# A change to a kernel

A Trainium2 kernel in raw Bass for eight cores. Each change is traced through the code before it is run; then its result is given, and at the end why.

## The inputs

From the reference program:

~~~python
D_MODEL = 1024
BATCH = 8
SEQ = 2048
DEPTH = 4
DEC_BATCH = 128
DEC_SEQ = 4
PAST_LEN = 16384
D_MIX = D_MODEL
D_POOL = D_MIX // 4
POOL_WINDOWS = (2, 4, 8, 16)
POOL_GROUPS = len(POOL_WINDOWS)
POOL_GC = D_POOL // POOL_GROUPS
POOL_PAST = max(POOL_WINDOWS) - 1
D_SCONV = (D_MIX - D_POOL) // 2
D_CCONV = D_MIX - D_POOL - D_SCONV
SCONV_K = 3
CCONV_K = 31
FFN_K = 3
D_FF = ((8 * D_MODEL // 3 + 127) // 128) * 128
D_IN = D_POOL + 3 * D_SCONV + 2 * D_CCONV
EPS = 1e-6
def setup_inputs(seed: int = 0) -> dict:
    key = jax.random.key(seed)
    ks = iter(jax.random.split(key, 32))
    def nrm(shape, s):
        return jax.random.normal(next(ks), shape, jnp.float32) * s
    return {
        "x_prompt": nrm((BATCH, SEQ, D_MODEL), 1.0),
        "x_sample": nrm((DEC_BATCH, DEC_SEQ, D_MODEL), 1.0),
        "c_prompt": nrm((BATCH, D_MODEL), 1.0),
        "c_sample": nrm((DEC_BATCH, D_MODEL), 1.0),
        "state_pool": nrm((DEPTH, DEC_BATCH, POOL_PAST, D_POOL), 1.0),
        "state_sconv": nrm((DEPTH, DEC_BATCH, SCONV_K - 1, D_SCONV), 1.0),
        "state_cconv": nrm((DEPTH, DEC_BATCH, CCONV_K - 1, D_CCONV), 0.5),
        "state_ffn": nrm((DEPTH, DEC_BATCH, FFN_K - 1, 2 * D_FF), 1.0),
        "w_ada": nrm((DEPTH, D_MODEL, 6 * D_MODEL), 0.5 * D_MODEL ** -0.5),
        "b_ada": nrm((DEPTH, 6 * D_MODEL), 0.01),
        "g_mix_pre": 1.0 + nrm((DEPTH, D_MODEL), 0.05),
        "g_mix_post": 1.0 + nrm((DEPTH, D_MODEL), 0.05),
        "g_ffn_pre": 1.0 + nrm((DEPTH, D_MODEL), 0.05),
        "g_ffn_post": 1.0 + nrm((DEPTH, D_MODEL), 0.05),
        "w_in": nrm((DEPTH, D_MODEL, D_IN), D_MODEL ** -0.5),
        "pool_w": nrm((DEPTH, POOL_GROUPS, POOL_GC, POOL_GC), POOL_GC ** -0.5),
        "pool_scale": 1.0 + nrm((DEPTH, D_POOL), 0.1),
        "sconv_w": nrm((DEPTH, SCONV_K, D_SCONV), SCONV_K ** -0.5),
        "cconv_w": nrm((DEPTH, CCONV_K, D_CCONV), CCONV_K ** -0.5),
        "cconv_b": nrm((DEPTH, D_CCONV), 0.01),
        "cln_g": 1.0 + nrm((DEPTH, D_CCONV), 0.05),
        "cln_b": nrm((DEPTH, D_CCONV), 0.01),
        "w_out": nrm((DEPTH, D_MIX, D_MODEL), D_MIX ** -0.5),
        "w_up": nrm((DEPTH, D_MODEL, 2 * D_FF), D_MODEL ** -0.5),
        "ffn_conv_w": nrm((DEPTH, FFN_K, 2 * D_FF), FFN_K ** -0.5),
        "w_down": nrm((DEPTH, D_FF, D_MODEL), D_FF ** -0.5),
    }
~~~

## The kernel

This version passes the check below. Parts that the changes do not touch are left out, as marked.

~~~python
import numpy as np
import concourse.bass as bass
import concourse.mybir as mybir
from concourse.bass_utils import run_bass_kernel_spmd
F32 = mybir.dt.float32
BF16 = mybir.dt.bfloat16
AF = mybir.ActivationFunctionType
ALU = mybir.AluOpType
NCORES = 8
D = 1024
KC = 8
DEPTH = 4
SEQ = 2048
NS = 64
DP, DS, DC, DFF = 256, 384, 384, 2816
DIN = 2176
NFC = 44
NPAIR = 22
EPS = 1e-6
NPC = 512
NPIECE = SEQ // NPC
NCOL = NPC + NS
HP, HS, HC, HF = 15, 2, 30, 2
RPW = NPC + 28
OT_P, OT_S = 0, 2 * (HP + NS)
OT_C = OT_S + 3 * (HS + 32)
OT_F = OT_C + 3 * (HC + NS)
NOT = OT_F + NFC * (HF + 32)
PO = {}
_o = 0
for _n, _r in (("b_ada", 48), ("g_mix_pre", 8), ("g_mix_post", 8), ("g_ffn_pre", 8), ("g_ffn_post", 8),
               ("pool_scale", 2), ("sconv_w", 9), ("cconv_w", 96), ("cconv_b", 3), ("cln_g", 3),
               ("cln_b", 3), ("ffn_conv_w", 132)):
    PO[_n] = _o
    _o += _r
NPT = _o
# ... lines 37 to 43 stand in the diff
    return NPC if seg == "p" else NS
class Done:
    def __init__(self, nc, name, known, step=1):
        self.sem, self.name, self.step, self.known = nc.alloc_semaphore(name), name, step, known
        self.value, self.made = 0, {}
    def inc(self, key):
        self.value += self.step
        self.made[key] = self.value
        return self.sem
    def at(self, key):
        if self.known is None:
            return self.made.get(key, self.step)
        return self.known[self.name][key]
class Queue:
    def __init__(self, engine):
        self.engine, self.past = engine, {}
    def wait_ge(self, done, key):
        v = done.at(key)
        if self.past.get(done.name, 0) < v:
            self.engine.wait_ge(done.sem, v)
            self.past[done.name] = v
class Banks:
    def __init__(self, banks):
        self.banks, self.groups, self.of = banks, [], {}
    def take(self, g):
        n = len(self.groups)
        self.of[g] = self.banks[n % len(self.banks)]
        self.groups.append(g)
        return self.of[g], (self.groups[n - len(self.banks)] if n >= len(self.banks) else None)
def program(nc, known):
    def din(name, shape):
        return nc.dram_tensor(name, list(shape), F32, kind="ExternalInput").ap()
    def dout(name, shape):
        return nc.dram_tensor(name, list(shape), F32, kind="ExternalOutput").ap()
    xp_d = din("xp", [NPIECE, 128, KC * NPC])
    xs_d = din("xs", [128, KC * NS])
    cc_d = din("cc", [128, KC * 17])
    stp_d = din("st_pool", [DEPTH, 128, 2 * 16 * HP])
    sts_d = din("st_sconv", [DEPTH, 128, 3 * 16 * HS])
    stc_d = din("st_cconv", [DEPTH, 128, 3 * 16 * (HC + 4)])
    stf_d = din("st_ffn", [DEPTH, 128, NFC * 16 * HF])
    wada_d = din("w_ada", [DEPTH, 16, 128, KC * 384])
    pt_d = din("ptab", [128, DEPTH * NPT])
    win_d = {name: din(f"w_in_{name}", [DEPTH, 128, KC * n]) for name, c0, n in WIN_PARTS}
    pw_d = din("pool_w", [2, 64, DEPTH * 2 * 64])
# ... lines 89 to 94 stand in the diff
    oop_d = dout("o_old_pool", [DEPTH, 128, 2 * 16 * HP])
    ooc_d = dout("o_old_cconv", [DEPTH, 128, 3 * 16 * (HC + 4)])
    nwords = 53100
    arena = nc.alloc_sbuf_tensor("arena", [128, nwords], F32)
    psum = nc.alloc_psum_tensor("psum", [128, 4096], F32)
    top = [0]
    def alloc(words):
        lo = top[0]
        top[0] += words
        assert top[0] <= nwords, top[0]
        return lo
# ... lines 106 to 108 left out
    def new(words, dt=F32):
        return at(alloc(words), words, dt)
# ... lines 111 to 119 left out
    CAT = chunks(hc_lo + KC * NCOL // 2, KC, BF16)
# ... lines 121 to 137 left out
    HALO_S = [new(3 * HS).rearrange("p (c n) -> p c n", c=3) for _ in range(DEPTH)]
    HALO_C = [new(3 * HC // 2, BF16).rearrange("p (c n) -> p c n", c=3) for _ in range(DEPTH)]
    HALO_F = [new(NFC * HF // 2, BF16).rearrange("p (c r) -> p c r", c=NFC) for _ in range(DEPTH)]
    MODT = new(48 * 17).rearrange("p (c s) -> p c s", c=48)
    UPSP = new(2 * 16 * HP).rearrange("p (c b r) -> p c b r", c=2, r=HP)
    ZSP = new(3 * 16 * HS).rearrange("p (c b r) -> p c b r", c=3, r=HS)
    UPS = new(NFC * 16 * HF // 2, BF16).rearrange("p (c b r) -> p c b r", c=NFC, b=16)
    OT = new(NOT)
    TAIL_P = OT[:, OT_P:OT_S].rearrange("p (c n) -> p c n", c=2)
    TAIL_S = OT[:, OT_S:OT_C].rearrange("p (c n) -> p c n", c=3)
    GT = OT[:, OT_C:OT_F].rearrange("p (c n) -> p c n", c=3)
    FST = OT[:, OT_F:NOT].rearrange("p (c n) -> p c n", c=NFC)
    def padded(lo, hist, dt):
# ... lines 151 to 164 stand in the diff
    GATE = [at(vq_lo + i * NCOL, NCOL) for i in range(2)]
    CA = at(vq_lo + 2 * NCOL, NCOL)
    LNM, LNR = new(512), new(512)
    CW = new(96 * 16, BF16).rearrange("p (k n) -> p k n", k=96)
    RP = [new(4 * RPW // 2, BF16).rearrange("p (g n) -> p g n", g=4) for _ in range(3)]
    RPS = [at(hc_lo + i * 2 * 16 * (HC + 4), 2 * 16 * (HC + 4), BF16).rearrange("p (g n) -> p g n", g=4) for i in range(2)]
    m_hi = top[0]
    top[0] = m_lo
    UPB = [padded(alloc((HF + NPC + 16 * (HF + 4)) // 2), HF, BF16) for _ in range(NUPB)]
    ACC = [new(NCOL) for _ in range(NACC)]
    top[0] = max(top[0], m_hi)
    bank = [psum[:, i * 512:(i + 1) * 512] for i in range(8)]
    ring = Banks([bank[i] for i in (0, 1, 2, 3, 4, 6)])
    STAT = {"p": bank[5], "s": bank[7][:, 0:NS]}
    def pcol(l, name, idx):
        o = PO[name] + idx
        return PT[:, l, o:o + 1]
# ... lines 182 to 185 left out
    def by4(ap):
        return ap.rearrange("p (b j) -> p b j", j=4)
    pe_done, act_done, dve_done = Done(nc, "pe_done", known), Done(nc, "act_done", known), Done(nc, "dve_done", known)
    pool_done = Done(nc, "pool_done", known)
    pt_in, cc_in, xs_in = Done(nc, "pt_in", known, 16), Done(nc, "cc_in", known, 16), Done(nc, "xs_in", known, 16)
    x_in = [Done(nc, f"x_in{k}", known, 16) for k in range(KC)]
    y_out = [Done(nc, f"y_out{k}", known, 16) for k in range(KC)]
    ys_out = Done(nc, "ys_out", known, 16)
    stp_in, sts_in, stc_in, stf_in = [Done(nc, name, known, 16) for name in ("stp_in", "sts_in", "stc_in", "stf_in")]
# ... lines 195 to 205 stand in the diff
    wplan = []
    def plan_mod(l, blk):
        wplan.append((("ada", l, blk), wada_d[l, blk], KC, 384, ("mod", l, blk)))
    for blk in range(16):
        plan_mod(0, blk)
    for q in range(NPIECE):
        seg = segs_of(q)[-1]
        for l in range(DEPTH):
            for name, c0, n in WIN_PARTS:
# ... lines 215 to 246 left out
    def pe_program():
        def take(g):
            out, before = ring.take(g)
            if before is not None:
                pe.wait_ge(FREED_BY[before[0]], ("free", before))
            return out
        def wait_weights(key):
            pe.wait_ge(w_in[windex[key] % NWS], key)
        def group(g, seg, nk, lhs, rhs, split=None):
# ... lines 256 to 260 left out
            ins.then_inc(pe_done.inc(g), 1)
        def stat(n, seg, k):
# ... lines 263 to 265 left out
            nc.tensor.matmul(STAT[seg], lhsT=ones_b, rhs=sq_buf((n, seg, k)), start=(k == 0), stop=(k == KC - 1)
                             ).then_inc(pe_done.inc(("st", n, seg, k)), 1)
        def mod_block(l, blk):
# ... lines 269 to 275 left out
            ins.then_inc(pe_done.inc(("mod", l, blk)), 1)
# ... lines 277 to 279 left out
        def out_proj(l, q, sub, nk, src, wname):
            n = (l, q, f"post{sub}")
            for mo in range(KC):
                key = (wname, l, q, mo)
                wait_weights(key)
                wv = wview(key)
                for seg in segs_of(q):
                    split = None
                    if sub == 0 and mo == 0:
                        for c in range(2):
                            pe.wait_ge(act_done, ("cat", l, q, c, seg))
                        for c in range(2, 5):
                            pe.wait_ge(dve_done, ("cat", l, q, c, seg))
                        for c in range(5, 8):
                            pe.wait_ge(act_done, ("cat", l, q, c, seg))
# ... lines 295 to 303 left out
        def mix(l, q):
            segs = segs_of(q)
# ... lines 306 to 308 left out
            def project(name, c, first=False):
                wait_weights((name, l, q))
                wv = wview((name, l, q))
                for seg in segs:
                    split = None
                    if first and seg == "p":
                        wait_h(l, q, 0, range(4))
                        split = (4, lambda: wait_h(l, q, 0, range(4, KC)))
                    if first and seg == "s":
# ... lines 318 to 331 stand in the diff
                    if seg == "p":
                        pe.wait_ge(rp_in[c], ("rp", l, q, c))
                    else:
                        pe.wait_ge(rps_in[c % 2], ("rps", l, c))
                    out = take(("cv", l, q, c, seg))
                    for i in range(8):
                        for g in range(4):
                            if seg == "p":
                                rhs = RP[c][:, g, 4 * i:4 * i + NPC]
# ... lines 341 to 344 left out
                    ins.then_inc(pe_done.inc(("cv", l, q, c, seg)), 1)
# ... lines 346 to 358 left out
        def ffn(l, q):
            segs = segs_of(q)
# ... lines 361 to 385 left out
    def act_program():
        def run(out, in_, func, **kw):
            return nc.scalar.activation(out=out, in_=in_, func=func, **kw)
        def square(n, seg, k, src):
            i = sq_index[(n, seg, k)]
            if i >= NSQ:
                n0, s0, k0 = sq_order[i - NSQ]
                act.wait_ge(pe_done, ("st", n0, s0, k0))
            return run(sq_buf((n, seg, k)), src, AF.Square)
        def root(n, seg):
            act.wait_ge(pe_done, ("st", n, seg, KC - 1))
# ... lines 397 to 401 left out
        def prenorm(l, q, sub):
            n = (l, q, f"pre{sub}")
            for seg in segs_of(q):
                for k in range(KC):
                    if l == 0 and sub == 0:
                        if seg == "p":
                            act.wait_ge(x_in[k], ("x", q, k))
                        else:
                            act.wait_ge(xs_in, ("xs",))
# ... lines 411 to 417 left out
            if l == 0 and sub == 0 and q:
                for k in range(KC):
                    act.wait_ge(y_out[k], ("y", q - 1, k))
# ... lines 421 to 424 left out
        def out_proj(l, q, sub, dst):
            n = (l, q, f"post{sub}")
            for mo in range(KC):
                for seg in segs_of(q):
                    g = (f"o{sub}", l, q, mo, seg)
                    act.wait_ge(pe_done, g)
                    src = ring.of[g][:, 0:ncols(seg)]
                    if seg == "p":
                        run(dst[seg][mo], src, AF.Identity, scale=dvc(l, 3 * sub + 2, mo)).then_inc(act_done.inc(("y", n, mo, seg)), 1)
                    else:
                        run(dst[seg][mo], src, AF.Copy).then_inc(act_done.inc(("y", n, mo, seg)), 1)
                    square(n, seg, mo, src).then_inc(act_done.inc(("sq", n, seg, mo)), 1)
# ... lines 437 to 439 left out
        def mix(l, q):
            segs, last = segs_of(q), q == NPIECE - 1
            prenorm(l, q, 0)
            def gate(name, i, c, func, scale=1.0):
                if i >= 2:
                    act.wait_ge(dve_done, ("gate_read", l, q, i - 2, segs[-1]))
                for seg in segs:
                    g = (name, l, q, c, seg)
                    act.wait_ge(pe_done, g)
# ... lines 449 to 457 stand in the diff
                for seg in segs:
                    g = ("up", l, q, ch, seg)
                    act.wait_ge(pe_done, g)
                    if seg == "p":
# ... lines 462 to 468 stand in the diff
                    o, n = (0, NPC) if seg == "p" else (NPC, NS)
                    act.wait_ge(pe_done, g)
                    run(VB[:, c, o:o + n], ring.of[g][:, 0:n], AF.Identity, bias=pcol(l, "cconv_b", c)
                        ).then_inc(act_done.inc(("vb", l, q, c, seg)), 1)
                    act_done.made[("free", g)] = act_done.value
                    act.wait_ge(act_done, ("vb", l, q, c, seg))
                    run(VQ[:, c, o:o + n], VB[:, c, o:o + n], AF.Square).then_inc(act_done.inc(("vq", l, q, c, seg)), 1)
            for ch in range(2):
                for seg in segs:
                    g = ("pm", l, q, ch, seg)
                    act.wait_ge(pe_done, g)
                    run(CAT[seg][ch], ring.of[g][:, 0:ncols(seg)], AF.Identity, scale=pcol(l, "pool_scale", ch)
                        ).then_inc(act_done.inc(("cat", l, q, ch, seg)), 1)
                    act_done.made[("free", g)] = act_done.value
            for seg in segs:
# ... lines 484 to 488 left out
                for c in range(3):
                    act.wait_ge(dve_done, ("ln", l, q, c, seg))
                    run(CAT[seg][5 + c], VB[:, c, o:o + n], AF.Silu, bias=pcol(l, "cln_b", c), scale=pcol(l, "cln_g", c)
                        ).then_inc(act_done.inc(("cat", l, q, 5 + c, seg)), 1)
            out_proj(l, q, 0, MX)
        def ffn(l, q):
            segs, first, last = segs_of(q), q == 0, q == NPIECE - 1
            prenorm(l, q, 1)
            for j in range(NPAIR):
                for gv in range(2):
# ... lines 499 to 501 left out
                    if i >= NUPB:
                        act.wait_ge(dve_done, ("tap", l, q, i - NUPB, segs[-1]))
# ... lines 504 to 510 left out
                    act.wait_ge(pe_done, g)
                    src = ring.of[g]
                    if first and i == 0:
                        act.wait_ge(dve_done, ("zero_f", l))
                    run(U[:, HF:HF + NPC], src, AF.Copy).then_inc(act_done.inc(("uc", l, q, i)), 1)
# ... lines 516 to 523 left out
                    if "s" in segs:
                        gs = ("u", l, q, j, gv, "s")
# ... lines 526 to 552 left out
    def dve_program():
# ... lines 554 to 576 left out
        def postnorm(l, q, sub, src):
# ... lines 578 to 580 left out
            for k in range(KC):
# ... lines 582 to 584 left out
                v.tensor_tensor(out=TN[k % NTN][:, 0:NPC], in0=src["p"][k], in1=RS["p"], op=ALU.mult).then_inc(dve_done.inc(("t", n, k)), 1)
# ... lines 586 to 590 left out
            if "s" in segs_of(q):
# ... lines 592 to 594 left out
                v.tensor_tensor(out=t, in0=src["sall"], in1=per_token_rs(), op=ALU.mult).then_inc(dve_done.inc(("ts", n, 0)), 1)
                dve_done.made[("rs_read", n, "p")] = dve_done.value
                dve.wait_ge(dve_done, ("ts", n, 0))
                v.tensor_tensor(out=t4, in0=t4, in1=per_token(l, 3 * sub + 2), op=ALU.mult).then_inc(dve_done.inc(("ts", n, 1)), 1)
                dve.wait_ge(dve_done, ("ts", n, 1))
                v.tensor_tensor(out=X["sall"], in0=X["sall"], in1=t, op=ALU.add).then_inc(dve_done.inc(("x", l, q, sub, 0, "s")), 1)
# ... lines 601 to 609 left out
        def mod_block(l, blk):
            g = ("mod", l, blk)
            dve.wait_ge(pe_done, g)
            o = PO["b_ada"] + blk * 3
            v.tensor_tensor(out=MODT[:, blk * 3:blk * 3 + 3, :], in0=ring.of[g][:, 0:51].rearrange("p (c s) -> p c s", c=3),
                            in1=PT[:, l, o:o + 3].unsqueeze(2).to_broadcast([128, 3, 17]), op=ALU.add).then_inc(dve_done.inc(("free", g)), 1)
        def mod_finish(l):
            dve.wait_ge(dve_done, ("free", ("mod", l, 15)))
            dv = DVA[l]
            for sub, (gpre, gpost) in enumerate((("g_mix_pre", "g_mix_post"), ("g_ffn_pre", "g_ffn_post"))):
# ... lines 620 to 625 left out
                v.tensor_scalar(out=dv[:, 3 * sub + 2], in0=MODT[:, m0 + 16:m0 + 24, :], scalar1=32.0, scalar2=None, op0=ALU.mult
                                ).then_inc(dve_done.inc(("dv", l, sub, 1)), 1)
                dve.wait_ge(dve_done, ("dv", l, sub, 0))
                v.tensor_tensor(out=dv[:, 3 * sub], in0=dv[:, 3 * sub], in1=gp, op=ALU.mult)
                dve.wait_ge(dve_done, ("dv", l, sub, 1))
                v.tensor_tensor(out=dv[:, 3 * sub + 2], in0=dv[:, 3 * sub + 2], in1=gq, op=ALU.mult).then_inc(dve_done.inc(("dva", l, sub)), 1)
        def mix(l, q):
            segs, first, last = segs_of(q), q == 0, q == NPIECE - 1
# ... lines 634 to 706 stand in the diff
                else:
                    gs = ("ga", l, q, c, "s")
                    dve.wait_ge(pe_done, gs)
                    dve.wait_ge(act_done, ("free", ("gb", l, q, c, "s")))
                    a4, s4 = by4(ring.of[gs][:, 0:NS]), by4(sg[:, NPC:NCOL])
                    dve.wait_ge(stc_in, ("stc", l, 2))
                    v.tensor_scalar(out=Gs[:, :, 0:HC], in0=Gs[:, :, 0:HC], scalar1=2.0, scalar2=None, op0=ALU.mult)
                    v.scalar_tensor_tensor(out=Gs[:, :, HC:HC + 4], in0=s4, scalar=1.0, in1=a4, op0=ALU.add, op1=ALU.mult
                                           ).then_inc(dve_done.inc(("glus", l, q, c)), 1)
                    if c == 0 and l:
                        dve.wait_ge(ot_out["c"], ("c", l - 1))
                    v.scalar_tensor_tensor(out=GT[:, c, 0:HC], in0=sg[:, NPC - HC:NPC], scalar=1.0, in1=ring.of[g][:, NPC - HC:NPC],
                                           op0=ALU.add, op1=ALU.mult)
                    v.scalar_tensor_tensor(out=GT[:, c, HC:HC + NS].rearrange("p (j b) -> p j b", j=4), in0=s4.rearrange("p b j -> p j b"),
                                           scalar=1.0, in1=a4.rearrange("p b j -> p j b"), op0=ALU.add, op1=ALU.mult
                                           ).then_inc(dve_done.inc(("tail_c2", l, c)), 1)
                    dve.wait_ge(dve_done, ("tail_c2", l, c))
                    v.tensor_scalar(out=GT[:, c, :], in0=GT[:, c, :], scalar1=0.5, scalar2=None, op0=ALU.mult
# ... lines 725 to 732 stand in the diff
                else:
                    v.tensor_copy(out=UPx[0][:, 0:HP], in_=HALO_P[l][:, ch, :]).then_inc(dve_done.inc(("uph", l, q, ch)), 1)
                dve.wait_ge(dve_done, ("uph", l, q, ch))
                dve.wait_ge(act_done, ("free", ("up", l, q, ch, "p")))
                if not last:
                    v.tensor_copy(out=HALO_P[l][:, ch, :], in_=UPx[0][:, NPC:NPC + HP]).then_inc(dve_done.inc(("halo_p", l, q, ch)), 1)
                if "s" in segs:
                    dve.wait_ge(stp_in, ("stp", l))
                    v.tensor_copy(out=UPx[1][:, :, 0:HP], in_=UPSP[:, ch]).then_inc(dve_done.inc(("ups", l, q, ch)), 1)
                    dve_done.made[("upsp_read", l, ch)] = dve_done.value
                    dve.wait_ge(dve_done, ("ups", l, q, ch))
                    dve.wait_ge(act_done, ("free", ("up", l, q, ch, "s")))
                for seg in segs:
# ... lines 746 to 758 left out
                    for half, ws in ((0, w1), (1, w2)):
# ... lines 760 to 764 left out
                        else:
                            ins = v.scalar_tensor_tensor(out=PLS[ch][pr, 0:NPC], in0=ws[pr, HP:n], scalar=iw, in1=e[pr, HP:n],
                                                         op0=ALU.mult, op1=ALU.subtract)
                            if first:
                                ins.then_inc(dve_done.inc(("pls0", l, ch, half)), 1)
                                v.tensor_tensor(out=TN[half][pr, 0:HP], in0=ws[pr, HP:2 * HP], in1=invcnt[pr, ch, :], op=ALU.mult
                                                ).then_inc(dve_done.inc(("plst", l, ch, half)), 1)
                                dve.wait_ge(dve_done, ("plst", l, ch, half))
                                ins = v.tensor_tensor(out=PLS[ch][pr, 0:HP], in0=TN[half][pr, 0:HP], in1=e[pr, HP:2 * HP], op=ALU.subtract)
                    ins.then_inc(dve_done.inc(("pls", l, q, ch, seg)), 1)
                    dve_done.made[("up_read", l, q, ch)] = dve_done.value
                if last:
                    if ch == 0 and l:
                        dve.wait_ge(ot_out["p"], ("p", l - 1))
                    v.tensor_copy(out=TAIL_P[:, ch, 0:HP], in_=UPx[0][:, NPC:NPC + HP])
# ... lines 780 to 785 stand in the diff
                dve.wait_ge(pe_done, ("ln1", l, q, seg))
                v.tensor_scalar(out=LNM[:, 0:n], in0=s1, scalar1=1.0 / DC, scalar2=None, op0=ALU.mult
                                ).then_inc(dve_done.inc(("free", ("ln1", l, q, seg))), 1)
                dve.wait_ge(dve_done, ("free", ("ln1", l, q, seg)))
                v.tensor_tensor(out=t, in0=LNM[:, 0:n], in1=LNM[:, 0:n], op=ALU.mult).then_inc(dve_done.inc(("lnt", l, q, seg)), 1)
                dve.wait_ge(dve_done, ("lnt", l, q, seg))
                dve.wait_ge(pe_done, ("ln2", l, q, seg))
                v.scalar_tensor_tensor(out=LNR[:, 0:n], in0=s2, scalar=1.0 / DC, in1=t, op0=ALU.mult, op1=ALU.subtract
# ... lines 794 to 796 left out
                for c in range(3):
# ... lines 798 to 800 left out
                    v.tensor_tensor(out=vb, in0=vb, in1=LNR[:, 0:n], op=ALU.mult).then_inc(dve_done.inc(("ln", l, q, c, seg)), 1)
            postnorm(l, q, 0, MX)
        def ffn(l, q):
            segs, first = segs_of(q), q == 0
# ... lines 805 to 809 left out
            for j in range(NPAIR):
                for gv in range(2):
# ... lines 812 to 814 left out
                    for kk in (1, 0):
                        wk = pcol(l, "ffn_conv_w", kk * NFC + ci)
                        for seg in segs:
# ... lines 818 to 821 left out
                            dst = acc[:, 0:NPC] if seg == "p" else by4(acc[:, NPC:NCOL])
                            v.scalar_tensor_tensor(out=dst, in0=U[:, kk:kk + NPC] if seg == "p" else Us[:, :, kk:kk + 4], scalar=wk, in1=dst,
                                                   op0=ALU.mult, op1=ALU.add
                                                   ).then_inc(dve_done.inc(("tap1" if kk else "tap", l, q, i, seg)), 1)
                nn = NCOL if "s" in segs else NPC
                dve.wait_ge(act_done, ("silu", l, q, j))
                dve.wait_ge(dve_done, ("tap", l, q, 2 * j + 1, segs[-1]))
                v.tensor_tensor(out=AA["full"][:, j, 0:nn], in0=ACC[(2 * j) % NACC][:, 0:nn], in1=ACC[(2 * j + 1) % NACC][:, 0:nn],
                                op=ALU.mult).then_inc(dve_done.inc(("a", l, q, j)), 1)
# ... lines 831 to 835 left out
        dve.wait_ge(pool_done, ("iota",))
# ... lines 837 to 841 left out
        v.tensor_tensor(out=eye[:, 0:64], in0=eye[:, 0:64], in1=eye[:, 64:128], op=ALU.add).then_inc(dve_done.inc(("id2",)), 1)
        dve.wait_ge(dve_done, ("id2",))
        v.tensor_tensor(out=eye[:, 0:32], in0=eye[:, 0:32], in1=eye[:, 32:64], op=ALU.add).then_inc(dve_done.inc(("id3",)), 1)
        dve.wait_ge(dve_done, ("id3",))
        v.tensor_scalar(out=eye32, in0=eye[:, 0:32], scalar1=0.5, scalar2=None, op0=ALU.mult).then_inc(dve_done.inc(("eye",)), 1)
# ... lines 847 to 859 left out
        dve.wait_ge(pt_in, ("pt",))
# ... lines 861 to 868 left out
    def pool_program():
        nc.gpsimd.iota(TN[0][:, 0:128].bitcast(mybir.dt.int32), pattern=[[1, 128]], base=0, channel_multiplier=-1
                       ).then_inc(pool_done.inc(("iota",)), 1)
        pool.wait_ge(dve_done, ("pw0",))
        for h in range(2):
            nc.gpsimd.dma_start(out=PW[64 * h:64 * h + 64, :, :, 64 * h:64 * h + 64], in_=pw_d[h].rearrange("p (l c n) -> p l c n", l=DEPTH, c=2)
                                ).then_inc(pw_in.inc(("pw", h)), 16)
        for i, (key, src, nk, n, _) in enumerate(wplan):
            s = i % NWS
            before = wplan[i - NWS] if i >= NWS else None
            if key[0] == "wo" and key[2] == NPIECE - 1 and key[3] == 4:
                l = key[1]
# ... lines 881 to 891 stand in the diff
                    if before is not None:
                        last = before[4]
                        if before[0][0] == "wu":
                            last = last[:4] + (g,) + last[5:]
                        pool.wait_ge(pe_done, last)
                    nc.gpsimd.dma_start(out=whalf(key, g).rearrange("p k c -> p (k c)"), in_=src[g]).then_inc(wh_in[s][g].inc(key), 16)
                continue
            if before is not None:
# ... lines 900 to 905 stand in the diff
            last = q == NPIECE - 1
            for k in range(KC):
                if q:
                    sp.wait_ge(dve_done, ("x", DEPTH - 1, q - 1, 1, k, "p"))
                nc.sync.dma_start(out=X["p"][k], in_=xp_d[q, :, k * NPC:(k + 1) * NPC]).then_inc(x_in[k].inc(("x", q, k)), 16)
                if q:
                    nc.sync.dma_start(out=yp_d[q - 1, :, k * NPC:(k + 1) * NPC], in_=FF["p"][k]).then_inc(y_out[k].inc(("y", q - 1, k)), 16)
            if last:
                nc.sync.dma_start(out=X["sall"], in_=xs_d.rearrange("p (k n) -> p k n", k=KC)).then_inc(xs_in.inc(("xs",)), 16)
            for l in range(DEPTH):
                if last:
                    if l:
                        sp.wait_ge(dve_done, ("upsp_read", l - 1, 1))
                    nc.sync.dma_start(out=UPSP.rearrange("p c b r -> p (c b r)"), in_=stp_d[l]).then_inc(stp_in.inc(("stp", l)), 16)
                    nc.sync.dma_start(out=ZSP.rearrange("p c b r -> p (c b r)"), in_=sts_d[l]).then_inc(sts_in.inc(("sts", l)), 16)
                elif q == 1:
                    nc.sync.dma_start(out=oop_d[l], in_=stp_d[l]).then_inc(copied.inc(("p", l)), 16)
# ... lines 923 to 936 stand in the diff
                    nc.sync.dma_start(out=ot_d[l, :, OT_C:OT_F], in_=OT[:, OT_C:OT_F]).then_inc(ot_out["c"].inc(("c", l)), 16)
                    sp.wait_ge(pe_done, ("up", l, q, 1, "s"))
# ... lines 939 to 951 stand in the diff
                    nc.sync.dma_start(out=ot_d[l, :, OT_F:NOT], in_=OT[:, OT_F:NOT]).then_inc(ot_out["f"].inc(("f", l)), 16)
        q = NPIECE - 1
        for k in range(KC):
            sp.wait_ge(dve_done, ("x", DEPTH - 1, q, 1, k, "p"))
            nc.sync.dma_start(out=yp_d[q, :, k * NPC:(k + 1) * NPC], in_=FF["p"][k]).then_inc(y_out[k].inc(("y", q, k)), 16)
        sp.wait_ge(dve_done, ("x", DEPTH - 1, q, 1, 0, "s"))
        nc.sync.dma_start(out=ys_d.rearrange("p (k n) -> p k n", k=KC), in_=X["sall"]).then_inc(ys_out.inc(("ys",)), 16)
        for done in (*y_out, ys_out, *ot_out.values(), copied):
            nc.sync.wait_ge(done.sem, done.value)
# ... lines 961 to 966 left out
def build():
    known = program(bass.Bass("TRN2", target_bir_lowering=False), None)
# ... lines 969 to 1032 left out
        for i, (lo, hi, n, hist, new) in enumerate(((OT_P, OT_S, 2, HP, 4), (OT_S, OT_C, 3, HS, 2), (OT_C, OT_F, 3, HC, 4),
                                                    (OT_F, NOT, NFC, HF, 2))):
# ... lines 1035 to 1041 left out
    return tuple(lay(o.astype(np.float32)) for o in outs)
~~~

## The check

Each version is built for the chip and then run in the instruction-level simulator with its race detector on. The run must end, and the outputs must be finite and agree with the reference within bounds. A version can fail by a data race, a semaphore race, a deadlock, NaN or inf, wrong values, a read of memory that it has not written, or a refusal by the build. The simulator fills memory that was never written with NaN and refuses most reads of bytes that still belong to an earlier tile.

## Change 1, to the kernel above

~~~diff
--- before.py
+++ after.py
@@ -37,7 +37,7 @@
 NWS = 5
 WSLOT = 1536
 NUPB, NACC, NTN, NSQ = 6, 8, 4, 3
-WIN_PARTS = (("hb", 256, 384), ("cg", 1024, 384), ("bg", 640, 384), ("ga", 1408, 384), ("gb", 1792, 384), ("up", 0, 256))
+WIN_PARTS = (("gb", 1792, 384), ("ga", 1408, 384), ("up", 0, 256), ("hb", 256, 384), ("cg", 1024, 384), ("bg", 640, 384))
 def segs_of(q):
     return ("p", "s") if q == NPIECE - 1 else ("p",)
 def ncols(seg):
@@ -89,6 +89,8 @@
     wout_d = din("w_out", [DEPTH, KC, 128, KC * 128])
     wup_d = din("w_up", [DEPTH, NPAIR, 2, 128, KC * 128])
     wdn_d = din("w_down", [DEPTH, KC, 128, NPAIR * 128])
+    gl_d = nc.dram_tensor("gated_rows", [3, 128, HC + NPC], BF16).ap()
+    gls_d = nc.dram_tensor("gated_rows_s", [3, 128, 16 * (HC + 4)], BF16).ap()
     yp_d = dout("yp", [NPIECE, 128, KC * NPC])
     ys_d = dout("ys", [128, KC * NS])
     ot_d = dout("o_tail", [DEPTH, 128, NOT])
@@ -151,14 +153,15 @@
         n = hist + NPC + 16 * (hist + 4)
         ap = at(lo, n if dt == F32 else n // 2, dt)
         return ap[:, 0:hist + NPC], ap[:, hist + NPC:n].rearrange("p (b j) -> p b j", j=hist + 4)
+    GLS = [new(8 * (HC + 4), BF16).rearrange("p (b j) -> p b j", j=HC + 4) for _ in range(3)]
     m_lo = top[0]
-    pw_, zw_, gw_ = HP + NPC + 16 * (HP + 4), HS + NPC + 16 * (HS + 4), (HC + NPC + 16 * (HC + 4)) // 2
+    pw_, zw_ = HP + NPC + 16 * (HP + 4), HS + NPC + 16 * (HS + 4)
     UPx = padded(alloc(pw_), HP, F32)
     W1 = padded(alloc(pw_), HP, F32)
     W2 = padded(alloc(pw_), HP, F32)
     PLS = [new(NCOL // 2, BF16) for _ in range(2)]
     ZB = [padded(alloc(zw_), HS, F32) for _ in range(2)]
-    GL = [padded(alloc(gw_), HC, BF16) for _ in range(3)]
+    GL = [(new((HC + NPC) // 2, BF16), GLS[c]) for c in range(3)]
     VB = new(3 * NCOL).rearrange("p (c n) -> p c n", c=3)
     vq_lo = alloc(3 * NCOL)
     VQ = at(vq_lo, 3 * NCOL).rearrange("p (c n) -> p c n", c=3)
@@ -195,11 +198,13 @@
     ot_out = {part: Done(nc, f"ot_out_{part}", known, 16) for part in "pscf"}
     copied = Done(nc, "copied", known, 16)
     rp_in = [Done(nc, f"rp_in{c}", known, 16) for c in range(3)]
+    gl_out = [Done(nc, f"gl_out{c}", known, 16) for c in range(3)]
+    gls_out = [Done(nc, f"gls_out{c}", known, 16) for c in range(3)]
     rps_in = [Done(nc, f"rps_in{i}", known, 16) for i in range(2)]
     pw_in = Done(nc, "pw_in", known, 16)
     w_in = [Done(nc, f"w_in{i}", known, 16) for i in range(NWS)]
     wh_in = [[Done(nc, f"wh_in{i}_{g}", known, 16) for g in range(2)] for i in range(NWS)]
-    dones = [*rp_in, *rps_in, pe_done, act_done, dve_done, pool_done, pt_in, cc_in, xs_in, *x_in, *y_out, ys_out, stp_in, sts_in, stc_in, stf_in,
+    dones = [*gl_out, *gls_out, *rp_in, *rps_in, pe_done, act_done, dve_done, pool_done, pt_in, cc_in, xs_in, *x_in, *y_out, ys_out, stp_in, sts_in, stc_in, stf_in,
              *ot_out.values(), copied, pw_in, *w_in,
              *[h for s in wh_in for h in s]]
     pe, act, dve, pool, sp = Queue(nc.tensor), Queue(nc.scalar), Queue(nc.vector), Queue(nc.gpsimd), Queue(nc.sync)
@@ -318,14 +323,14 @@
                         pe.wait_ge(dve_done, ("hs", l, q, 0))
                     group((name, l, q, c, seg), seg, KC, lambda k: wv[:, k, c * 128:(c + 1) * 128], lambda k: H[seg][k], split)
             for c in range(3):
-                project("hb", c, first=(c == 0))
-                project("cg", c)
-                project("bg", c)
-            for c in range(3):
-                project("gb", c)
+                project("gb", c, first=(c == 0))
                 project("ga", c)
             for ch in range(2):
                 project("up", ch)
+            for c in range(3):
+                project("hb", c)
+                project("cg", c)
+                project("bg", c)
             for c in range(3):
                 pe.wait_ge(dve_done, ("cw", l, q))
                 for seg in segs:
@@ -449,9 +454,7 @@
                     dst = GATE[i % 2][:, 0:NPC] if seg == "p" else GATE[i % 2][:, NPC:NCOL]
                     run(dst, ring.of[g][:, 0:ncols(seg)], func, scale=scale).then_inc(act_done.inc(("free", g)), 1)
             for c in range(3):
-                gate("hb", c, c, AF.Copy)
-            for c in range(3):
-                gate("gb", 3 + c, c, AF.Tanh, 0.5)
+                gate("gb", c, c, AF.Tanh, 0.5)
             for ch in range(2):
                 if ch:
                     act.wait_ge(dve_done, ("up_read", l, q, 0))
@@ -462,7 +465,9 @@
                         run(UPx[0][:, HP:HP + NPC], ring.of[g], AF.Copy).then_inc(act_done.inc(("free", g)), 1)
                     else:
                         run(UPx[1][:, :, HP:HP + 4], by4(ring.of[g][:, 0:NS]), AF.Copy).then_inc(act_done.inc(("free", g)), 1)
-            act.wait_ge(dve_done, ("gate_read", l, q, 5, segs[-1]))
+            for c in range(3):
+                gate("hb", 3 + c, c, AF.Copy)
+            act.wait_ge(dve_done, ("cat", l, q, 4, segs[-1]))
             for c in range(3):
                 for seg in segs:
                     g = ("cv", l, q, c, seg)
@@ -634,73 +639,19 @@
             prenorm(l, q, 0)
             taps(l, q)
             for c in range(3):
-                Z, Zs = ZB[c % 2]
-                if first:
-                    v.memset(Z[:, 0:HS], 0.0).then_inc(dve_done.inc(("zh", l, q, c)), 1)
-                else:
-                    v.tensor_copy(out=Z[:, 0:HS], in_=HALO_S[l][:, c, :]).then_inc(dve_done.inc(("zh", l, q, c)), 1)
-                g = ("cg", l, q, c, "p")
-                dve.wait_ge(pe_done, g)
-                dve.wait_ge(act_done, ("free", ("hb", l, q, c, "p")))
-                v.tensor_tensor(out=Z[:, HS:HS + NPC], in0=ring.of[g], in1=GATE[c % 2][:, 0:NPC], op=ALU.mult
-                                ).then_inc(dve_done.inc(("z", l, q, c)), 1)
-                dve_done.made[("free", g)] = dve_done.value
-                dve_done.made[("gate_read", l, q, c, "p")] = dve_done.value
-                if "s" in segs:
-                    gs = ("cg", l, q, c, "s")
-                    dve.wait_ge(sts_in, ("sts", l))
-                    v.tensor_copy(out=Zs[:, :, 0:HS], in_=ZSP[:, c])
-                    dve.wait_ge(pe_done, gs)
-                    dve.wait_ge(act_done, ("free", ("hb", l, q, c, "s")))
-                    v.tensor_tensor(out=Zs[:, :, HS:HS + 4], in0=by4(ring.of[gs][:, 0:NS]), in1=by4(GATE[c % 2][:, NPC:NCOL]), op=ALU.mult
-                                    ).then_inc(dve_done.inc(("zs", l, q, c)), 1)
-                    dve_done.made[("free", gs)] = dve_done.value
-                    dve_done.made[("gate_read", l, q, c, "s")] = dve_done.value
-                dve.wait_ge(dve_done, ("z", l, q, c))
-                if not last:
-                    v.tensor_copy(out=HALO_S[l][:, c, :], in_=Z[:, NPC:NPC + HS]).then_inc(dve_done.inc(("halo_s", l, q, c)), 1)
-                for seg in segs:
-                    dst = CA[:, 0:NPC] if seg == "p" else by4(CA[:, NPC:NCOL])
-                    if seg == "s":
-                        dve.wait_ge(dve_done, ("zs", l, q, c))
-                    for kk in range(3):
-                        src = Z[:, kk:kk + NPC] if seg == "p" else Zs[:, :, kk:kk + 4]
-                        wk = pcol(l, "sconv_w", kk * 3 + c)
-                        if kk == 0:
-                            v.tensor_scalar(out=dst, in0=src, scalar1=wk, scalar2=None, op0=ALU.mult
-                                            ).then_inc(dve_done.inc(("ca", l, q, c, seg, kk)), 1)
-                        else:
-                            dve.wait_ge(dve_done, ("ca", l, q, c, seg, kk - 1))
-                            v.scalar_tensor_tensor(out=dst, in0=src, scalar=wk, in1=dst, op0=ALU.mult, op1=ALU.add
-                                                   ).then_inc(dve_done.inc(("ca", l, q, c, seg, kk)), 1)
-                if last:
-                    if c == 0 and l:
-                        dve.wait_ge(ot_out["s"], ("s", l - 1))
-                    v.tensor_copy(out=TAIL_S[:, c, 0:HS], in_=Z[:, NPC:NPC + HS])
-                    v.tensor_copy(out=TAIL_S[:, c, HS:HS + 32].rearrange("p (j b) -> p j b", j=2),
-                                  in_=Zs[:, :, HS + 2:HS + 4].rearrange("p b j -> p j b")).then_inc(dve_done.inc(("tail_s", l, c)), 1)
-                for seg in segs:
-                    g = ("bg", l, q, c, seg)
-                    dve.wait_ge(pe_done, g)
-                    dve.wait_ge(dve_done, ("ca", l, q, c, seg, 2))
-                    v.tensor_tensor(out=CAT[seg][2 + c], in0=ring.of[g][:, 0:ncols(seg)],
-                                    in1=CA[:, 0:NPC] if seg == "p" else CA[:, NPC:NCOL], op=ALU.mult
-                                    ).then_inc(dve_done.inc(("cat", l, q, 2 + c, seg)), 1)
-                    dve_done.made[("free", g)] = dve_done.value
-            for c in range(3):
                 G, Gs = GL[c]
                 if first:
                     v.memset(G[:, 0:HC], 0.0)
                 else:
                     v.tensor_copy(out=G[:, 0:HC], in_=HALO_C[l][:, c, :])
                 g = ("ga", l, q, c, "p")
-                sg = GATE[(3 + c) % 2]
+                sg = GATE[c % 2]
                 dve.wait_ge(pe_done, g)
                 dve.wait_ge(act_done, ("free", ("gb", l, q, c, "p")))
                 v.scalar_tensor_tensor(out=G[:, HC:HC + NPC], in0=sg[:, 0:NPC], scalar=1.0, in1=ring.of[g], op0=ALU.add, op1=ALU.mult
                                 ).then_inc(dve_done.inc(("glu", l, q, c)), 1)
                 dve_done.made[("free", g)] = dve_done.value
-                dve_done.made[("gate_read", l, q, 3 + c, "p")] = dve_done.value
+                dve_done.made[("gate_read", l, q, c, "p")] = dve_done.value
                 if not last:
                     dve.wait_ge(dve_done, ("glu", l, q, c))
                     v.tensor_copy(out=HALO_C[l][:, c, :], in_=G[:, NPC:NPC + HC]).then_inc(dve_done.inc(("halo_c", l, q, c)), 1)
@@ -725,8 +676,8 @@
                                     ).then_inc(dve_done.inc(("tail_c", l, c)), 1)
                     dve_done.made[("free", g)] = dve_done.value
                     dve_done.made[("free", gs)] = dve_done.value
-                    dve_done.made[("gate_read", l, q, 3 + c, "p")] = dve_done.value
-                    dve_done.made[("gate_read", l, q, 3 + c, "s")] = dve_done.value
+                    dve_done.made[("gate_read", l, q, c, "p")] = dve_done.value
+                    dve_done.made[("gate_read", l, q, c, "s")] = dve_done.value
             for ch in range(2):
                 if first:
                     v.memset(UPx[0][:, 0:HP], 0.0).then_inc(dve_done.inc(("uph", l, q, ch)), 1)
@@ -780,6 +731,60 @@
                     v.tensor_copy(out=TAIL_P[:, ch, HP:HP + NS].rearrange("p (j b) -> p j b", j=4),
                                   in_=UPx[1][:, :, HP:HP + 4].rearrange("p b j -> p j b")).then_inc(dve_done.inc(("tail_p", l, ch)), 1)
                     dve_done.made[("up_read", l, q, ch)] = dve_done.value
+            for c in range(3):
+                Z, Zs = ZB[c % 2]
+                if first:
+                    v.memset(Z[:, 0:HS], 0.0).then_inc(dve_done.inc(("zh", l, q, c)), 1)
+                else:
+                    v.tensor_copy(out=Z[:, 0:HS], in_=HALO_S[l][:, c, :]).then_inc(dve_done.inc(("zh", l, q, c)), 1)
+                g = ("cg", l, q, c, "p")
+                dve.wait_ge(pe_done, g)
+                dve.wait_ge(act_done, ("free", ("hb", l, q, c, "p")))
+                v.tensor_tensor(out=Z[:, HS:HS + NPC], in0=ring.of[g], in1=GATE[(3 + c) % 2][:, 0:NPC], op=ALU.mult
+                                ).then_inc(dve_done.inc(("z", l, q, c)), 1)
+                dve_done.made[("free", g)] = dve_done.value
+                dve_done.made[("gate_read", l, q, 3 + c, "p")] = dve_done.value
+                if "s" in segs:
+                    gs = ("cg", l, q, c, "s")
+                    dve.wait_ge(sts_in, ("sts", l))
+                    v.tensor_copy(out=Zs[:, :, 0:HS], in_=ZSP[:, c])
+                    dve.wait_ge(pe_done, gs)
+                    dve.wait_ge(act_done, ("free", ("hb", l, q, c, "s")))
+                    v.tensor_tensor(out=Zs[:, :, HS:HS + 4], in0=by4(ring.of[gs][:, 0:NS]), in1=by4(GATE[(3 + c) % 2][:, NPC:NCOL]), op=ALU.mult
+                                    ).then_inc(dve_done.inc(("zs", l, q, c)), 1)
+                    dve_done.made[("free", gs)] = dve_done.value
+                    dve_done.made[("gate_read", l, q, 3 + c, "s")] = dve_done.value
+                dve.wait_ge(dve_done, ("z", l, q, c))
+                if not last:
+                    v.tensor_copy(out=HALO_S[l][:, c, :], in_=Z[:, NPC:NPC + HS]).then_inc(dve_done.inc(("halo_s", l, q, c)), 1)
+                for seg in segs:
+                    dst = CA[:, 0:NPC] if seg == "p" else by4(CA[:, NPC:NCOL])
+                    if seg == "s":
+                        dve.wait_ge(dve_done, ("zs", l, q, c))
+                    for kk in range(3):
+                        src = Z[:, kk:kk + NPC] if seg == "p" else Zs[:, :, kk:kk + 4]
+                        wk = pcol(l, "sconv_w", kk * 3 + c)
+                        if kk == 0:
+                            v.tensor_scalar(out=dst, in0=src, scalar1=wk, scalar2=None, op0=ALU.mult
+                                            ).then_inc(dve_done.inc(("ca", l, q, c, seg, kk)), 1)
+                        else:
+                            dve.wait_ge(dve_done, ("ca", l, q, c, seg, kk - 1))
+                            v.scalar_tensor_tensor(out=dst, in0=src, scalar=wk, in1=dst, op0=ALU.mult, op1=ALU.add
+                                                   ).then_inc(dve_done.inc(("ca", l, q, c, seg, kk)), 1)
+                if last:
+                    if c == 0 and l:
+                        dve.wait_ge(ot_out["s"], ("s", l - 1))
+                    v.tensor_copy(out=TAIL_S[:, c, 0:HS], in_=Z[:, NPC:NPC + HS])
+                    v.tensor_copy(out=TAIL_S[:, c, HS:HS + 32].rearrange("p (j b) -> p j b", j=2),
+                                  in_=Zs[:, :, HS + 2:HS + 4].rearrange("p b j -> p j b")).then_inc(dve_done.inc(("tail_s", l, c)), 1)
+                for seg in segs:
+                    g = ("bg", l, q, c, seg)
+                    dve.wait_ge(pe_done, g)
+                    dve.wait_ge(dve_done, ("ca", l, q, c, seg, 2))
+                    v.tensor_tensor(out=CAT[seg][2 + c], in0=ring.of[g][:, 0:ncols(seg)],
+                                    in1=CA[:, 0:NPC] if seg == "p" else CA[:, NPC:NCOL], op=ALU.mult
+                                    ).then_inc(dve_done.inc(("cat", l, q, 2 + c, seg)), 1)
+                    dve_done.made[("free", g)] = dve_done.value
             for seg in segs:
                 o, n = (0, NPC) if seg == "p" else (NPC, NS)
                 s1, s2, t = ring.of[("ln1", l, q, seg)][:, 0:n], ring.of[("ln2", l, q, seg)][:, 0:n], TN[2][:, 0:n]
@@ -881,11 +886,13 @@
                 if l:
                     pool.wait_ge(act_done, ("acc", l - 1, NPIECE - 1, 2 * NPAIR - 1, "s"))
                 nc.gpsimd.dma_start(out=UPS.rearrange("p c b r -> p (c b r)"), in_=stf_d[l]).then_inc(stf_in.inc(("stf", l)), 16)
-            if key == ("up", key[1], NPIECE - 1):
-                l = key[1]
-                pool.wait_ge(pe_done, ("o1", l - 1, NPIECE - 1, KC - 1, "s") if l else ("o1", DEPTH - 1, NPIECE - 2, KC - 1, "p"))
+            if key[0] == "wd" and key[3] == 0 and (key[2] == NPIECE - 1 or key[1:3] == (DEPTH - 1, NPIECE - 2)) and key[1:3] != (DEPTH - 1, NPIECE - 1):
+                l = key[1] + 1 if key[2] == NPIECE - 1 else 0
                 for c in range(3):
-                    nc.gpsimd.dma_start(out=GL[c][1].rearrange("p b j -> p (b j)"), in_=stc_d[l, :, c * 544:(c + 1) * 544]
+                    if l:
+                        pool.wait_ge(pe_done, ("cv", l - 1, NPIECE - 1, c, "s"))
+                for c in range(3):
+                    nc.gpsimd.dma_start(out=GLS[c].rearrange("p b j -> p (b j)"), in_=stc_d[l, :, c * 544:(c + 1) * 544]
                                         ).then_inc(stc_in.inc(("stc", l, c)), 16)
             if key[0] == "wu":
                 for g in range(2):
@@ -900,6 +907,13 @@
                 pool.wait_ge(pe_done, before[4])
             nc.gpsimd.dma_start(out=wview(key).rearrange("p k c -> p (k c)"), in_=src).then_inc(w_in[s].inc(key), 16)
     def sp_program():
+        def fours(l, q, c):
+            sp.wait_ge(gl_out[c], ("gl", l, q, c))
+            for t in range(4):
+                n = RPW - (t == 3)
+                nc.sync.dma_start(out=RP[c][32 * t:32 * t + 32, :, 0:n], in_=gl_d[c].rearrange("(g p) n -> p g n", g=4)[:, :, t:t + n]
+                                  ).then_inc(rp_in[c].inc(("rp", l, q, c)), 16)
+        before = None
         nc.sync.dma_start(out=CIN, in_=cc_d).then_inc(cc_in.inc(("cc",)), 16)
         nc.sync.dma_start(out=PT.rearrange("p l n -> p (l n)"), in_=pt_d).then_inc(pt_in.inc(("pt",)), 16)
         for q in range(NPIECE):
@@ -923,14 +937,19 @@
                     nc.sync.dma_start(out=ooc_d[l], in_=stc_d[l]).then_inc(copied.inc(("c", l)), 16)
                 for c in range(3):
                     sp.wait_ge(dve_done, ("glu", l, q, c))
-                    if not last:
-                        sp.wait_ge(dve_done, ("halo_c", l, q, c))
-                    for g in range(4):
-                        for t in range(4):
-                            n = RPW - (t == 3)
-                            nc.sync.dma_start(out=RP[c][32 * t:32 * t + 32, g, 0:n], in_=GL[c][0][32 * g:32 * g + 32, t:t + n]
-                                              ).then_inc(rp_in[c].inc(("rp", l, q, c)), 16)
+                    if before:
+                        sp.wait_ge(rp_in[c], ("rp", *before, c))
+                    nc.sync.dma_start(out=gl_d[c], in_=GL[c][0]).then_inc(gl_out[c].inc(("gl", l, q, c)), 16)
+                    if c:
+                        fours(l, q, c - 1)
+                fours(l, q, 2)
+                before = (l, q)
                 if last:
+                    for c in range(3):
+                        sp.wait_ge(dve_done, ("glus", l, q, c))
+                        if l:
+                            sp.wait_ge(rps_in[c % 2], ("rps", l - 1, c))
+                        nc.sync.dma_start(out=gls_d[c], in_=GLS[c].rearrange("p b j -> p (b j)")).then_inc(gls_out[c].inc(("gls", l, c)), 16)
                     sp.wait_ge(dve_done, ("tail_s", l, 2))
                     nc.sync.dma_start(out=ot_d[l, :, OT_S:OT_C], in_=OT[:, OT_S:OT_C]).then_inc(ot_out["s"].inc(("s", l)), 16)
                     sp.wait_ge(dve_done, ("tail_c", l, 2))
@@ -939,13 +958,12 @@
                     for c in range(3):
                         if c == 2:
                             sp.wait_ge(pe_done, ("cv", l, q, 0, "s"))
-                        sp.wait_ge(dve_done, ("glus", l, q, c))
-                        for g in range(4):
-                            for t in range(4):
-                                n = 16 * (HC + 4) - t
-                                nc.sync.dma_start(out=RPS[c % 2][32 * t:32 * t + 32, g, 0:n],
-                                                  in_=GL[c][1][32 * g:32 * g + 32].rearrange("p b j -> p (b j)")[:, t:t + n]
-                                                  ).then_inc(rps_in[c % 2].inc(("rps", l, c)), 16)
+                        sp.wait_ge(gls_out[c], ("gls", l, c))
+                        for t in range(4):
+                            n = 16 * (HC + 4) - t
+                            nc.sync.dma_start(out=RPS[c % 2][32 * t:32 * t + 32, :, 0:n],
+                                              in_=gls_d[c].rearrange("(g p) n -> p g n", g=4)[:, :, t:t + n]
+                                              ).then_inc(rps_in[c % 2].inc(("rps", l, c)), 16)
                     sp.wait_ge(dve_done, ("tail_p", l, 1))
                     nc.sync.dma_start(out=ot_d[l, :, OT_P:OT_S], in_=OT[:, OT_P:OT_S]).then_inc(ot_out["p"].inc(("p", l)), 16)
                     sp.wait_ge(act_done, ("fst", l, NPAIR - 1, 1))
~~~

### Trace

1. Hunks in order.
 - `WIN_PARTS`: order of projections and weight loads becomes gb, ga, up, hb, cg, bg.
 - `gl_d` [3,128,542] and `gls_d` [3,128,544], bf16 DRAM scratch.
 - `GLS`: three 272-word tiles before `m_lo`; the `GL` padded tiles shrink to 271 words inside the region.
 - `gl_out`, `gls_out`: three semaphores each, step 16.
 - PE: gb/ga, then up, then hb/cg/bg, then cv.
 - ACT: gate indices 0..2 become gb and 3..5 become hb; the wait before VB/VQ becomes `("cat", l, q, 4, segs[-1])`.
 - DVE: the Z/CA/bg block moves behind the pool block; gate buffers are renumbered.
 - Pool queue: the stc load moves to the previous layer's first `wd` key.
 - SP: `fours` replaces 16 SBUF-to-SBUF copies by a DRAM write and 4 reads; RPS likewise.

2. Space. The m region loses 3·272 words for the s parts and `GLS` adds 3·272 outside. The mix side (UPx, W1 and W2 alone 2493, RP 3240, VB and VQ 3456) exceeds the ffn side, 6·305 + 8·576 = 6438, so m_hi dominates and the total is unchanged.

3. Shapes in `fours`. RPW = 540; t=0 reads 0:540, t=2 reads 2:542, t=3 reads 3:542 (n=539). gl_d holds 542 columns. The SBUF side is 32 partitions on dim 0, then g, then n, so later dims stay inside a partition. Both sides are bf16, so the SP queue performs no cast, which the Trainium skill's DMA page allows only from GpSimd. The stc load casts F32 to bf16 and stays on gpsimd. These operands are legal.

4. Is gl_d ordered? The write is followed by `sp.wait_ge(gl_out[c], ("gl", l, q, c))` before the four reads. The next layer's write waits `rp_in[c]` at `before`, the full 64 per round (64, 128, ...). At trip 0 `before` is None, and nothing has read. Each semaphore's next round starts only after its previous full count was waited on, so mixed increments cannot satisfy a wait. gls_d: write after `glus`, reads after `gls_out`, rewrite after `("rps", l - 1, c)`. Ordered.

5. RP and GL reuse. RP[c] is rewritten after glu of the next layer, which waits on PE's ga; PE's MATMULs complete in program order, so the earlier cv is finished. GL[c][0] is rewritten by DVE only after that layer's first `H` chunks exist, which lie behind cv, behind rp_in, behind gl_out. Removing the `halo_c` wait leaves only DVE reading G beside a DMA read of G, which is harmless; the halo itself stays on DVE.

6. Gates. i = 0,1,2 use GATE 0,1,0; hb gets i = 3,4,5 with GATE 1,0,1. DVE reads `GATE[c % 2]` for ga and `GATE[(3 + c) % 2]` for cg, and publishes gate_read c and 3+c. ACT at i=3 waits gate_read 1, which is produced in the first DVE block. GATE and CA overlay VQ; is CA finished before VQ is written? cat 4 is the last CA reader, and the wait on it closes this.

7. Deadlock? For one segment PE's ring order is gb0, ga0, ..., up1, hb0, cg0, bg0, ..., bg2 (index 16), cv0 (17). cv0 wants index 11, hb1, which ACT frees before it waits for cat 4. ACT up1 waits up_read 0, and DVE runs the pool block right after ga. In the last piece SP waits tail_s 2 before the RPS loads, and DVE's tail_s needs no cv. No cycle appears. The bodies of the left-out release table are not printed.

8. GLS prefetch. For l=0 the trigger is (3, 2), with no earlier user. DVE waits `("stc", l, 2)`, the total of the three loads. Closed.

9. RPS destination. `RPS = [at(hc_lo + i * 2 * 16 * (HC + 4), ...)]`: 1088 words each, so hc_lo to hc_lo+2176. CAT starts at `hc_lo + KC * NCOL // 2`, 2304 words in: the first 2304 words have exactly the size of eight bf16 chunks of NCOL columns, that is H. The allocation line for H is left out, but the name, the size and the retained wait `sp.wait_ge(pe_done, ("up", l, q, 1, "s"))` immediately ahead of the RPS loads agree: that wait served as "PE has read H for the last time", since up was the last projection.

10. Does it still serve so? PE now runs up 1 before hb, cg and bg, all of which read `H[seg][k]` as rhs. After the "up" wait nine projections per segment remain. Do other SP waits cover them? Before it SP waits `("tail_s", l, 2)`, now emitted late, in the moved Z block. At c=2, DVE has waited cg 2 p and s and, through the earlier iterations, bg 0 and bg 1. The wait on `("bg", l, q, 2, seg)` stands after tail_s in the loop. So SP's knowledge reaches cg 2 s and stops short of bg 2 p and bg 2 s.

11. The remaining SP waits before the first RPS DMA are `tail_c`, issued in the earlier block, `gls_out` and rps_in of l-1. None carries bg 2. The c=0 DMA writes 1088 words over the first H chunks, while bg 2's matmuls for the p and s segments may still be reading them. The c=1 DMA writes RPS[1], words 1088 to 2176, without any further wait. Only c=2 waits cv 0 s. The conflict arises in the last piece, at every layer, l=0 first.

12. Would timing hide it? DVE performs six tap instructions between cg 2 and tail_s, and the loads take microseconds, so bg 2 may well finish first and the values could be right. No semaphore orders the DMA write after that read, however. PE and DMA are independent, and the Trainium skill's overview calls unsynchronised access to the same memory a real hazard. A race detector looks for such an ordering.

13. Weighing: the scratch DRAM, gates and GLS close by lines quoted, and the ring but for the left-out release table. The unsatisfied one is the stale "up" wait guarding RPS over H, left behind by the reordering, with tail_s covering all but the bg 2 projections. The forecast is a data race between the RPS loads and bg 2's reads of H, resting on H occupying the words before CAT.

Verdict before the run: it fails with a data race (chance of passing: 10 in 100).

### Result

The version failed with a data race.

~~~text
RaceCondition: Single-core race (core 0)
WRITE(arena) without proper synchronization with prior op READ(arena) which is PE instruction #12177, but this WRITE is only synchronized with PE instructions through #12176. The current op is SDMA packets on HWDGE queue of SP (qSPDynamicHW) engines 0,1,2,3,4,5,6,7,8,9,10,11,12,13,14,15 (#269 on engine 0).
Prior Instruction I-14622 :  PE Matmult out=[dt.float32@psum_set:[[4096, 128], [1, 512]]] in=[dt.bfloat16@arena_set+9216:[[106200, 128], [1, 512]], dt.bfloat16@arena_set+37504:[[106200, 128], [1, 128]]] start_tensor_calc=True stop_tensor_calc=False tile_size=(128, 128) tile_position=(0, 0) 
Current Instruction I-42089 :  SP DMACopy out=[dt.bfloat16@arena_set+9216:[[106200, 32], [544, 4], [1, 544]]] in=[dt.bfloat16@gated_rows_s_set:[[544, 32], [17408, 4], [1, 544]]] queue=qSPDynamicHW mode=Copy oob_is_err=True cce_op=AluOpType.bypass single_packet=False ant_dge_precooked=True  update:S[rps_in0]+=16
~~~

## Trying a fix

Steps 9 to 11 found it. The SP copy from `gated_rows_s`, raising `rps_in0`, writes at 9216, where PE instruction #12177 reads its 512-column input. Coverage ends at #12176, likely the end of cg 2 s; #12177 is then the first matmul of bg 2 p. The repair must wait for bg 2 s.

~~~diff
--- before.py
+++ after.py
@@ -955,5 +955,5 @@
                     sp.wait_ge(dve_done, ("tail_c", l, 2))
                     nc.sync.dma_start(out=ot_d[l, :, OT_C:OT_F], in_=OT[:, OT_C:OT_F]).then_inc(ot_out["c"].inc(("c", l)), 16)
-                    sp.wait_ge(pe_done, ("up", l, q, 1, "s"))
+                    sp.wait_ge(pe_done, ("bg", l, q, 2, "s"))
                     for c in range(3):
                         if c == 2:
~~~

bg 2 s is the last projection, and PE completes matmuls in program order, so its count covers every read of H before either RPS load. The new risk is a cycle, but bg 2 needs only weights and banks freed by ACT and DVE, neither of which needs these loads. ZSP, whose reads now follow `upsp_read`, stays covered by the wait on tail_s. The left-out lines keep a small risk of a second fault. Chance of passing: 88 in 100.

The patched version passed the check.

The run confirms the new wait: the race is gone and no deadlock or second fault appears in the simulator; the patched version was not run on a chip. It cures the fault, since every `RPS` load now follows the last projection's reads of `H`. It gives up only the overlap of those loads with `bg` 2, which was the fault. Which projection's last matmul #12176 is remains inferred, since the body of `group` is left out.

## Why change 1 failed

The deciding rule, from the message and the Trainium skill's overview, is that independent processors touching the same memory without synchronisation, at least one of them writing, are a hazard. Before the change `up` was the last projection, so SP's wait on it covered every read of `H`; the change moved `hb`, `cg` and `bg` behind it. A chip could feed `bg` 2 overwritten `H`; whether timing would show it was not run.

The trace in hindsight. Steps 10 and 11 decided it.

Step 11 is false in "without any further wait": the `c = 1` load also follows `sp.wait_ge(gls_out[c], ("gls", l, c))`. That wait carries no `bg` 2 read. The step's list of the remaining SP waits also leaves out `glu`, `rp_in`, `gl_out` and `glus`. None of these carries a `bg` 2 read either, so the finding stands.

Step 9 inferred from a left-out line that `H` occupies the words before `CAT`. The offset that the message gives to both accesses bears that out for the first chunk. Step 7 left the unprinted release table open. The patched version, with the same ring order, ran to the end.

To carry over. When projections are reordered, recheck every wait that names the formerly last reader of a buffer, here `up` guarding `RPS` laid over `H`, and move it to the new last reader. Count how far any neighbouring wait reaches before relying on it.
